# A change to a kernel

A Trainium2 kernel in raw Bass. Each change is traced through the code before it is run; then its result is given, and at the end why.

## The inputs

From the reference program:

~~~python
D_MODEL = 1024
BATCH = 1
SEQ = 1024
DEPTH = 1
POOL_WIDTH = D_MODEL // 2
POOL_WINDOWS = (2, 4, 8, 16)
POOL_GROUP = POOL_WIDTH // len(POOL_WINDOWS)
LRU_WIDTH = D_MODEL - POOL_WIDTH
LRU_HEADS = 8
LRU_HEAD_DIM = LRU_WIDTH // LRU_HEADS
CONV_WIDTH = 4
LRU_C = 8.0
MIX_WIDTH = POOL_WIDTH + LRU_WIDTH
IN_WIDTH = POOL_WIDTH + 2 * LRU_WIDTH
D_FF = ((8 * D_MODEL // 3 + 255) // 256) * 256
EPS = 1e-6
kernel_name = "hymba_pool_rglru_block"
_drawn_inputs = setup_inputs
def setup_inputs(seed: int = 0) -> dict:
    key = jax.random.key(seed)
    ks = jax.random.split(key, 24)
    f32 = jnp.float32
    def nrm(k, shape, fan_in):
        return jax.random.normal(k, shape, f32) * (fan_in ** -0.5)
    def gain(k, shape):
        return 1.0 + 0.05 * jax.random.normal(k, shape, f32)
    x = jax.random.normal(ks[0], (BATCH, SEQ, D_MODEL), f32)
    ln1_g = gain(ks[1], (DEPTH, D_MODEL))
    w_in = nrm(ks[2], (DEPTH, D_MODEL, IN_WIDTH), D_MODEL)
    pool_w = nrm(ks[3], (DEPTH, len(POOL_WINDOWS), POOL_GROUP, POOL_GROUP), POOL_GROUP)
    pool_scale = 1.0 + 0.1 * jax.random.normal(ks[4], (DEPTH, POOL_WIDTH), f32)
    conv_w = nrm(ks[5], (DEPTH, CONV_WIDTH, LRU_WIDTH), CONV_WIDTH)
    conv_b = 0.02 * jax.random.normal(ks[6], (DEPTH, LRU_WIDTH), f32)
    w_a = nrm(ks[7], (DEPTH, LRU_HEADS, LRU_HEAD_DIM, LRU_HEAD_DIM), LRU_HEAD_DIM)
    b_a = 0.02 * jax.random.normal(ks[8], (DEPTH, LRU_WIDTH), f32)
    w_i = nrm(ks[9], (DEPTH, LRU_HEADS, LRU_HEAD_DIM, LRU_HEAD_DIM), LRU_HEAD_DIM)
    b_i = 0.02 * jax.random.normal(ks[10], (DEPTH, LRU_WIDTH), f32)
    u = jax.random.uniform(ks[11], (DEPTH, LRU_WIDTH), f32, minval=0.9, maxval=0.999)
    s = u ** (1.0 / LRU_C)
    lam = jnp.log(s) - jnp.log1p(-s)
    gn_pool_g = gain(ks[12], (DEPTH, POOL_WIDTH))
    gn_lru_g = gain(ks[13], (DEPTH, LRU_WIDTH))
    w_out = nrm(ks[14], (DEPTH, MIX_WIDTH, D_MODEL), MIX_WIDTH)
    ln2_g = gain(ks[15], (DEPTH, D_MODEL))
    w_ffn_gate = nrm(ks[16], (DEPTH, D_MODEL, D_FF), D_MODEL)
    w_ffn_up = nrm(ks[17], (DEPTH, D_MODEL, D_FF), D_MODEL)
    w_ffn_down = nrm(ks[18], (DEPTH, D_FF, D_MODEL), D_FF)
    lnf_g = gain(ks[19], (D_MODEL,))
    return {"x": x, "ln1_g": ln1_g, "w_in": w_in, "pool_w": pool_w, "pool_scale": pool_scale,
            "conv_w": conv_w, "conv_b": conv_b, "w_a": w_a, "b_a": b_a, "w_i": w_i, "b_i": b_i,
            "lam": lam, "gn_pool_g": gn_pool_g, "gn_lru_g": gn_lru_g, "w_out": w_out,
            "ln2_g": ln2_g, "w_ffn_gate": w_ffn_gate, "w_ffn_up": w_ffn_up,
            "w_ffn_down": w_ffn_down, "lnf_g": lnf_g}
def setup_inputs(seed=0):
    import zlib
    import numpy as np
    out = dict(_drawn_inputs(seed))
    spreads = {}
    factors = {'b_a': 21.86, 'b_i': 8.0}
    for name, (base, spread) in spreads.items():
        noise = np.random.default_rng([zlib.crc32(name.encode()), seed]).standard_normal(out[name].shape)
        drawn = base * np.exp(spread * noise) if base else spread * noise
        out[name] = __import__('jax').numpy.asarray(drawn.astype(out[name].dtype))
    for name, factor in factors.items():
        out[name] = (out[name] * factor).astype(out[name].dtype)
    return out
~~~

## The kernel

This version passes the check below. Parts that the changes do not touch are left out, as marked.

~~~python
from contextlib import ExitStack
import concourse.bass as bass
from concourse import mybir
F32 = mybir.dt.float32
F32R = mybir.dt.float32r
ALU = mybir.AluOpType
ACT = mybir.ActivationFunctionType
P = 128
KIB = 1024
def hymba_pool_rglru_block(nc, x, ln1_g, w_in, pool_w, pool_scale, conv_w, conv_b, w_a, b_a, w_i, b_i,
                           lam, gn_pool_g, gn_lru_g, w_out, ln2_g, w_gate, w_up, w_down, lnf_g, out):
    S, D = x.shape[1], x.shape[2]
    HALF = S // 2
    TT = S // P
    KT = D // P
    GW = pool_w.shape[1] * pool_w.shape[2]
    GT = GW // P
    TAPS = conv_w.shape[1]
    HD = w_a.shape[2]
    F = w_gate.shape[2]
    FT = F // P
    NP = FT // 2
    KH = KT // 2
    PAD = 16
    WINDOWS = (2, 4, 8, 16)
    EPS = 1e-6
    LRU_C = 8.0
    COLS = list(range(GT, 2 * GT)) + list(range(GT)) + list(range(2 * GT, 3 * GT))
    NC_IN = len(COLS)
# ... lines 30 to 36 left out
    hid_ops = nc.dram_tensor("hid_ops", [NP, 7, P, HALF], F32, kind="Internal")
    with ExitStack() as ctx:
        BASE = (nc.sbuf_base + 255) // 256 * 256
        ctx.enter_context(nc.sbuf_tensor("arena", [P, 207 * 256], F32))
        def at(name, kib, shape, dt=F32):
            return nc.alloc_sbuf_tensor_at(name, shape, dt, offset=BASE + int(kib * KIB))
# ... lines 43 to 66 left out
        RING = 4
        RING_AT = (184.25, 188.25, 192.25, 112)
# ... lines 69 to 72 left out
        def blk(j):
            return 34 + 4 * j if j < 4 else 66 + 4 * (j - 4)
# ... lines 75 to 80 left out
        def part(base, first, tokens):
            return [base + 4 * (first + k) + 2 * tokens for k in range(KH)]
# ... lines 83 to 90 left out
        FREE_END = [104, 106, 108, 110, 112, 114, 184.25, 186.25, 188.25]
        EARLY, STEPS = 4, 5
        RING_H = (FREE_RAW0 + FREE_END[0:1], FREE_B11[0:4] + FREE_END[1:2], FREE_B11[4:8] + FREE_END[2:3],
# ... lines 94 to 99 left out
        DN_AT = FREE_B21 + FREE_T3 + FREE_T1 + FREE_T4 + FREE_B22 + FREE_END[5:]
        DN_ORDER = [("11", k) for k in range(NP)] + [(b, k) for k in range(NP) for b in ("22", "12")] \
# ... lines 102 to 108 left out
        ident = at("ident", 202.5, [P, P])
        vec = at("vec", 203, [P, 64])
        invp = at("invp", 203.25, [P, PAD])
        ones = at("ones", 203.375, [P, 8])
# ... lines 113 to 121 left out
        grstd = at("grstd", 205.25, [P, 2 * TT])
        sp = at("sp", 205.5, [P, 8, GT])
        dfix = at("dfix", 205.75, [P, PAD])
        early = at("early", 205.875, [P, 8])
        vrows = at("vrows", 206, [P, P])
        psum = [ctx.enter_context(nc.psum_tensor(f"bank{b}", [P, 512], F32)) for b in range(8)]
        pj, pg, pt = psum[0:4], psum[4:6], psum[6:8]
        def sem(name):
            return ctx.enter_context(nc.semaphore(name))
# ... lines 131 to 149 left out
        w_hi_ok = sem("w_hi_ok")
        exp_ok = sem("exp_ok")
        vec_ok = sem("vec_ok")
        u_ok = sem("u_ok")
        u_first_ok = sem("u_first_ok")
# ... lines 155 to 170 left out
        dve_step = sem("dve_step")
        abs_ok, decay_ok = sem("abs_ok"), sem("decay_ok")
        diag_ok = sem("diag_ok")
        var_ok = sem("var_ok")
# ... lines 175 to 211 left out
        tail_ok = sem("tail_ok")
        VEC, row = {}, 0
        for name, rows in (("conv_w", TAPS * GT), ("conv_b", GT), ("b_a", GT), ("b_i", GT), ("lam", GT),
                           ("pool_scale", GT), ("gn_pool", GT), ("gn_lru", GT)):
            VEC[name] = row
            row += rows
        NROWS = row
        def v(name, j):
            return vec[:, VEC[name] + j:VEC[name] + j + 1]
        def f32(ap):
            return ap.bitcast(F32)
        def cols(c):
            return slice(c * P, (c + 1) * P)
        def half(i):
            return slice(i * HALF, (i + 1) * HALF)
        def padded(i):
            return slice(PAD + i * HALF, PAD + (i + 1) * HALF)
# ... lines 229 to 234 left out
        PRODUCTS = ("M1", "M6", "M2", "M7", "M5", "M4", "M3")
        A_OF = {"M1": "A11", "M6": "S2", "M2": "A12", "M7": "S3", "M5": "S1", "M4": "A22", "M3": "S4"}
        CHAIN = {"M1": 0, "M2": 0, "M6": 1, "M7": 1, "M4": 1, "M5": 2, "M3": 2}
        OPENS = ("M1", "M6", "M5")
        SECOND = ("M1", "M2", "M6", "M7", "M5", "M4", "M3")
        def products(f):
            return SECOND if f == 1 else PRODUCTS
        def entry(f, pr):
            return 4 + 7 * (f - 1) + products(f).index(pr)
        NE = 4 + 7 * (FT - 1)
        ENTRIES = [(0, a) for a in ("A11", "A12", "A21", "A22")] \
            + [(f, A_OF[pr]) for f in range(1, FT) for pr in products(f)]
        T_HI = [("T3", 0), ("T2", 0), ("T1", 0), ("T3", 1), ("T2", 1), ("T1", 1), ("T4", 0), ("T4", 1)]
        def done(n):
            return n + 2 if n < 4 else 1 if n == 4 else n + 1
        def slot(n):
            return n if n < 4 else (n - 5) % RING
        def hi_of(n):
            return x_hi if n == 4 else r_hi[slot(n)]
        def lo_of(n):
            return x_lo if n == 4 else r_lo[slot(n)]
        def before(n):
            return n - 5 if n < 9 else n - 4
        WSUMS = ("S1", "S3", "S2", "S4")
        def wsum_count(f, name):
            return 4 * (f - 1) + WSUMS.index(name) + 1
        def a_block(f, name):
            g = gu_raw[f % 2]
            if name in wsum:
                return wsum[name][:]
            return {"A11": g[:, 0, 0:KH], "A12": g[:, 0, KH:KT], "A21": g[:, 1, 0:KH], "S3": g[:, 1, 0:KH],
                    "A22": g[:, 1, KH:KT]}[name]
        def chain_bank(f, c):
            return psum[(4 if f == 1 else 3 * (f % 2)) + c]
        NSTEP = 7 * NP
        DSUM_AT = {}
# ... lines 271 to 273 left out
        DSUMS = [nk for s in sorted(DSUM_AT) for nk in DSUM_AT[s]]
        DSUM_OF = {"M6": "T2", "M7": "T3", "M5": "T1", "M4": "T4"}
        def dsum_count(name, k):
            return DSUMS.index((name, k)) + 1
        D_BLOCK = {"M1": "11", "M6": "11", "M2": "21", "M7": "12", "M5": "12", "M4": "11", "M3": "22"}
        H_STORE = ("A11", "S2", "A12", "S3", "S1", "A22", "S4")
        D_QUAD = {"M6": (0, 1), "M2": (0, 0), "M7": (1, 1), "M5": (1, 1), "M4": (1, 0), "M3": (0, 1)}
        TAIL_K = range(NP - 4, NP)
        ADD_AT = {NP * (PRODUCTS.index(pr) + 1) + STEPS - 1 + m: (pr, m)
                  for pr in ("M6", "M2", "M7", "M5", "M4") for m in range(4)}
        KEEP_QUADS = ((0, 1), (1, 1), (1, 0))
        KEEP_AT = {NP + STEPS - 1: 1, NP + STEPS: 1, NP + STEPS + 1: 1, NP + STEPS + 2: 2, NP + STEPS + 3: 2,
                   NP + STEPS + 4: 2, NP + STEPS + 5: 2, NP + STEPS + 6: 1}
        FIN_ORDER = [4, 5, 6, 7, 0, 1, 2, 3]
        def quad(m, th, dh):
            return h[:, 4 * th + m, 512 * dh:512 * dh + 512]
        BATCHES = ((4, 6), (6, TT), (0, 4))
        NB = len(BATCHES)
        FIRST_PT = ((6, 7), (0, 1), (2, 3), (4, 5))
        def pt_of(n):
            return [psum[b] for b in (FIRST_PT[n] if n < 4 else (6, 7))]
        def sq_pos(n):
            return (n + 4) % TT if n < TT else n
        UNITS = [(0, 0), (1, 0), (0, 1), (1, 1)] + [(c, i) for c in range(2, NC_IN) for i in range(2)]
        def position(c, i):
            return UNITS.index((c, i))
        U_BY_ACT = [(c, i) for c, i in UNITS if i == 1 or not POOL0 <= c < GATE0]
        def u_count(c):
            return U_BY_ACT.index((c, 1)) + 1
        def after(c):
            return max(position(c, 0), position(c, 1)) + 1
        NCONST = 3 + 4 + PAD
        block = ctx.enter_context(nc.Block())
        @block.sync
        def _(sp_q):
            def load_w_in(c):
                if c >= 2:
                    sp_q.wait_ge(w_hi_ok, c - 1)
                    sp_q.wait_ge(w_lo_ok, c - 1)
                sp_q.dma_start(w_raw[:, c % 2], w_in_v[:, :, cols(COLS[c])]).then_inc(w_in_slot[c % 2], 16)
            def load_x(t):
                sp_q.dma_start(h[:, t, :], xf[cols(t), :]).then_inc(x_in[t], 16)
# ... lines 316 to 325 left out
            for name, src in (("conv_w", conv_w[0].rearrange("t (j p) -> (t j) p", p=P)),
                              ("conv_b", conv_b.rearrange("o (j p) -> (o j) p", p=P)),
                              ("b_a", b_a.rearrange("o (j p) -> (o j) p", p=P)),
                              ("b_i", b_i.rearrange("o (j p) -> (o j) p", p=P)),
                              ("lam", lam.rearrange("o (j p) -> (o j) p", p=P)),
                              ("pool_scale", pool_scale.rearrange("o (j p) -> (o j) p", p=P)),
                              ("gn_pool", gn_pool_g.rearrange("o (j p) -> (o j) p", p=P)),
                              ("gn_lru", gn_lru_g.rearrange("o (j p) -> (o j) p", p=P))):
                sp_q.dma_start(vrows[VEC[name]:VEC[name] + src.shape[0], :], src).then_inc(rows_in, 16)
            sp_q.wait_ge(zeroed, 2)
            for wt, dst in ((w_a, gate_w[0]), (w_i, gate_w[1])):
# ... lines 337 to 354 left out
            def load_gu(f):
                for w, view in enumerate((w_gate_v, w_up_v)):
                    sp_q.dma_start(gu_raw[f % 2][:, w], view[:, :, cols(f)]).then_inc(gu_in[f % 2], 16)
# ... lines 358 to 363 left out
            def put(p, name, src):
                sp_q.dma_start(hid_ops[p, H_STORE.index(name)], src).then_inc(hid_out, 16)
            def store_first(p):
                sp_q.wait_ge(hid1_ok, 2 * p + 2)
                put(p, "A11", hid[0][0][:])
                put(p, "A12", hid[1][0][:])
            def store_second(p):
                sp_q.wait_ge(hid2_ok, 2 * p + 2)
                put(p, "A22", hid[1][1][:])
                sp_q.wait_ge(hsum_ok, 4 * p + 4)
                put(p, "S1", hsum["S1"][:])
                put(p, "S3", hid[0][1][:])
                put(p, "S2", hsum["S2"][:])
                put(p, "S4", hsum["S4"][:])
# ... lines 378 to 383 left out
            def load_h(s):
                sp_q.wait_ge(r_lo_ok, entry(FT - 2, "M3") + 1)
                sp_q.wait_ge(hid_out, 16 * 7 * (s + 1))
                sp_q.dma_start(h_raw[s][:], hid_ops[s, 0]).then_inc(h_raw_in[s], 16)
            def load_dn(lo, hi):
                for j in range(lo, hi):
                    b, k = DN_ORDER[j]
                    kh, dh = int(b[0]) - 1, int(b[1]) - 1
                    row = (2 * k + kh) * P
                    sp_q.dma_start(dn[b, k][:], w_down[0, row:row + P, 512 * dh:512 * dh + 512])\
                        .then_inc(dn_in[b, k], 16)
# ... lines 395 to 420 left out
            def step(ins):
                nonlocal steps
                steps += 1
                ins.then_inc(zeroed, 1)
                pool.wait_ge(zeroed, steps)
# ... lines 426 to 436 left out
            def split_w(c):
                pool.wait_ge(w_hi_ok, c + 1)
                pool.tensor_tensor(w_lo[c % 2][:], w_raw[:, c % 2], f32(w_hi[c % 2][:]), ALU.subtract)\
                    .then_inc(w_lo_ok, 1)
# ... lines 441 to 455 left out
            def add_lru_squares(g):
                pool.wait_ge(lsq_ok, g + 1)
                if g >= 2:
                    pool.wait_ge(ssum_ok, GT - 1 + g - 1)
                pool.tensor_tensor(ssum[1][:], ssum[1][:], rg[:], ALU.add).then_inc(ssum_ok, 1)
            add_lru_squares(1)
            def nT_lo_a(m):
                pool.wait_ge(raw_ok, 2 * m + 1)
                pool.wait_ge(n_hi_ok, 2 * (TT + m) + 1)
                pool.tensor_tensor(nT_lo[:, 0:KH, cols(m)], raw[0][:, :, cols(m)], f32(nT_hi[:, 0:KH, cols(m)]),
                                   ALU.subtract).then_inc(nlo_a_ok, 1)
            def split_entry(n):
                pool.wait_ge(r_hi_ok, n + 1)
                f, name = ENTRIES[n]
                pool.tensor_tensor(lo_of(n)[:], a_block(f, name), f32(hi_of(n)[:]), ALU.subtract)\
                    .then_inc(r_lo_ok, 1)
            for n in range(4 * TT):
                pool.wait_ge(ys_hi_ok, n + 1)
                pool.tensor_tensor(ys_lo[n % 2], y[n // (2 * TT)][:, :, cols(n % TT)], f32(ys_hi[n % 2]),
                                   ALU.subtract).then_inc(ys_lo_ok, 1)
                if n == 1:
                    add_lru_squares(2)
                if n == 2:
                    add_lru_squares(3)
                if n >= 3 * TT + 4:
                    nT_lo_a(n - 3 * TT - 4)
                if n >= 4 * TT - 3:
                    split_entry(n - 4 * TT + 3)
            for m in range(4, TT):
                nT_lo_a(m)
                if m == 5:
                    split_entry(3)
            for n in range(4, NE):
                split_entry(n)
        @block.scalar
        def _(act):
            def split_w(c):
                act.wait_ge(w_in_slot[c % 2], 16 * (c // 2 + 1))
                if c >= 2:
                    act.wait_ge(proj_ok, after(c - 2))
                act.copy(w_hi[c % 2][:], w_raw[:, c % 2]).then_inc(w_hi_ok, 1)
            def nT_hi_part(n):
                for b in range(2):
                    act.wait_ge(xT_ok, 2 * n + b + 1)
                    bank = pt_of(n)[b]
                    if n >= TT:
                        act.copy(raw[b][:, :, cols(n % TT)], bank[:].rearrange("p (k n) -> p k n", k=4))\
                            .then_inc(raw_ok, 1)
                    act.copy(nT_hi[:, 4 * b:4 * b + 4, cols(n % TT)],
                             bank[:].rearrange("p (k n) -> p k n", k=4)).then_inc(n_hi_ok, 1)
            def squares(n, t, scratch):
                if sq_pos(n) > 0:
                    act.wait_ge(sq_ok, sq_pos(n))
                src_ = h[:, t, :] if n < TT or n >= 2 * TT else h[:, t, :].rearrange("p (a b) -> p a b", a=KH)
                act.activation(scratch, src_, ACT.Square, accum_out=ssq[:, n:n + 1]).then_inc(sq_ok, 1)
            def norm_sqrt(n, lo, hi):
                act.wait_ge(var_ok, n)
                act.activation(sd[:, lo:hi], var[:, lo:hi], ACT.Sqrt).then_inc(sd_ok, 1)
            def x_squares(t):
                act.wait_ge(x_in[t], 16)
                squares(t, t, sumA[:, PAD:])
            act.dma_start(g_row[:], ln1_g.to_broadcast([P, D])).then_inc(grow_in, 16)
            act.wait_ge(consts, NCONST)
            act.activation(early[:], ones[:], ACT.Sqrt)
            nT_hi_part(0)
            nT_hi_part(1)
            split_w(0)
            nT_hi_part(2)
            nT_hi_part(3)
            split_w(1)
            x_squares(4)
            x_squares(5)
            norm_sqrt(1, *BATCHES[0])
            x_squares(6)
            x_squares(7)
            norm_sqrt(2, *BATCHES[1])
            for t in range(4):
                nT_hi_part(4 + t)
                x_squares(t)
            norm_sqrt(3, *BATCHES[2])
            act.wait_ge(vT_ok, 1)
            act.copy(vec[:, 0:NROWS], pg[0][:, 0:NROWS]).then_inc(vec_ok, 1)
            act.wait_ge(bcast_ok, 1)
            act.wait_ge(xs_ok, TT)
            act.copy(rb[:], pg[1][:]).then_inc(rb_ok, 1)
            def evacuate(c, i):
                u = position(c, i)
                act.wait_ge(proj_ok, u + 1)
                if i == 0 and c >= 2:
                    if c < POOL0 + 2:
                        act.wait_ge(xc_ok, c - 1)
                    elif c < GATE0 + 2:
                        act.wait_ge(d_ok, c - 1 - POOL0)
                    else:
                        act.wait_ge(lmul_ok, c - 1 - GATE0)
                if i == 0:
                    act.wait_ge(u_first_ok, c + 1)
                if c < POOL0:
                    if i == 0 and c == 0:
                        act.wait_ge(xT_ok, 2 * TT)
                        act.wait_ge(vec_ok, 1)
                    if i == 0 and c >= 2:
                        act.wait_ge(gates_ok, 4 * (c - 1))
                        act.wait_ge(ix_ok, c - 1)
                    if i == 0:
                        src_ = ub[c % 2][:, padded(0)]
                    else:
                        src_ = pj[u % 4][:]
                        act.copy(ub[c % 2][:, padded(i)], src_)
                    act.activation(xc[c % 2][:, half(i)], src_, ACT.Identity,
                                   bias=v("conv_b", c), scale=v("conv_w", (TAPS - 1) * GT + c)).then_inc(u_ok, 1)
                elif c < GATE0:
                    if i == 1:
                        act.copy(ub[c % 2][:, padded(i)], pj[u % 4][:]).then_inc(u_ok, 1)
                else:
                    src_ = ub[c % 2][:, padded(0)] if i == 0 else pj[u % 4][:]
                    act.activation(ub[c % 2][:, padded(i)], src_, ACT.Gelu_apprx_tanh).then_inc(u_ok, 1)
            def sigmoids(j, i):
                for g, (dst, bias) in enumerate(((rg[:], "b_a"), (ig_ring[j % 2], "b_i"))):
                    n = 4 * j + 2 * i + g
                    act.wait_ge(gates_ok, n + 1)
                    if i == 0 and g == 0 and j > 0:
                        act.wait_ge(a_ok, j)
                    if i == 0 and g == 1 and j > 1:
                        act.wait_ge(scan_ok, j - 1)
                    act.activation(dst[:, half(i)], pg[n % 2][:], ACT.Sigmoid, bias=v(bias, j)).then_inc(gate_evac, 1)
            def decay(j):
                act.wait_ge(gate_evac, 4 * j + 4)
                if j == 0:
                    act.wait_ge(decay_ok, 2)
                if j > 0:
                    act.wait_ge(scan_ok, j)
                act.activation(t2, rg[:], ACT.Tanh, scale=sp[:, 6, j:j + 1]).then_inc(t2_ok, 1)
                act.activation(ag[:], rg[:], ACT.Exp, scale=sp[:, 7, j:j + 1]).then_inc(a_ok, 1)
            def root(j):
                act.wait_ge(clamp_ok, j + 1)
                act.activation(t2, t2, ACT.Sqrt).then_inc(sqrt_ok, 1)
            def pool_squares(p):
                for i in range(2):
                    w = 2 * p + i
                    act.wait_ge(poolmm_ok, w + 1)
                    if w == 0:
                        act.wait_ge(scan_ok, GT)
                    if p >= 2 and i == 0:
                        act.wait_ge(ssum_ok, p - 1)
                    dst = ssum[0] if p == 0 else rg
                    act.activation(dst[:, half(i)], pg[w % 2][:], ACT.Square, scale=v("pool_scale", p))\
                        .then_inc(psq_ok, 1)
            def lru_squares(g):
                act.wait_ge(lmul_ok, g + 1)
                if g >= 1:
                    act.wait_ge(ssum_ok, GT - 1 + g - 1)
                dst = ssum[1] if g == 0 else rg
                act.activation(dst[:], y[1][:, g, :], ACT.Square).then_inc(lsq_ok, 1)
            def split_wo(q):
                act.wait_ge(wo_in, 16 * (q + 1))
                if q == 0:
                    act.wait_ge(poolmm_ok, 2 * GT)
                elif q == 1:
                    act.wait_ge(ss_ok, 2)
                else:
                    act.wait_ge(op_ok, TT * (q - 1))
                act.copy(wo_hi[q % 2][:], wo_raw).then_inc(wo_hi_ok, 1)
            def group_sqrt(g):
                act.wait_ge(var_ok, NB + g + 1)
                act.activation(gsd[:, g * TT:(g + 1) * TT], gvar[:, g * TT:(g + 1) * TT], ACT.Sqrt).then_inc(sd_ok, 1)
            def y_hi_part(n):
                if n == 0:
                    act.wait_ge(proj_ok, 2 * (NC_IN - 1))
                    act.wait_ge(pool_y, 2 * GT)
                if n == 2 * TT:
                    act.wait_ge(lru_y, GT)
                if n >= 2:
                    act.wait_ge(op_ok, n - 1)
                act.copy(ys_hi[n % 2], y[n // (2 * TT)][:, :, cols(n % TT)]).then_inc(ys_hi_ok, 1)
            for c, i in UNITS[0:3]:
                evacuate(c, i)
            split_w(2)
            evacuate(*UNITS[3])
            split_w(3)
            act.wait_ge(abs_ok, 1)
            act.activation(sp[:, 1], sp[:, 0], ACT.Exp, scale=-1.0).then_inc(exp_ok, 1)
            sigmoids(0, 0)
            for c in range(2, NC_IN):
                if 0 <= c - 2 < GT:
                    sigmoids(c - 2, 1)
                    decay(c - 2)
                evacuate(c, 0)
                if 0 <= c - 2 < GT:
                    root(c - 2)
                if 0 <= c - POOL0 - 2 < GT:
                    pool_squares(c - POOL0 - 2)
                if c == NC_IN - 1:
                    y_hi_part(0)
                    y_hi_part(1)
                    group_sqrt(0)
                evacuate(c, 1)
                if c + 2 < NC_IN:
                    split_w(c + 2)
                if 0 <= c - 1 < GT:
                    sigmoids(c - 1, 0)
                if c - 1 >= GATE0:
                    lru_squares(c - 1 - GATE0)
                if c == NC_IN - 2:
                    split_wo(0)
            def hi_entry(n):
                f, name = ENTRIES[n]
                if name in WSUMS:
                    act.wait_ge(wsum_ok, wsum_count(f, name))
                else:
                    act.wait_ge(gu_in[f % 2], 32 * (f // 2 + 1))
                if n >= 5:
                    act.wait_ge(ent_ok, done(before(n)))
                elif n == RING - 1:
                    act.wait_ge(op_ok, 4 * TT)
                act.copy(hi_of(n)[:], a_block(f, name)).then_inc(r_hi_ok, 1)
            lru_squares(GT - 1)
            for n in range(2, 3 * TT + 1):
                y_hi_part(n)
                if n == 5:
                    split_wo(1)
                if n == 6:
                    group_sqrt(1)
                if n == TT + 1:
                    split_wo(2)
                if n == 2 * TT + 1:
                    split_wo(3)
            for m in range(TT + 4):
                if m == 4:
                    act.wait_ge(op_ok, 3 * TT)
                if m >= 4:
                    nT_hi_part(TT + m - 4)
                if m < TT - 1:
                    y_hi_part(3 * TT + m + 1)
                if 4 <= m <= 6:
                    hi_entry(m - 4)
                if 1 <= m <= TT:
                    act.wait_ge(op_evac, 3 * TT + m)
                    squares(TT + m - 1, m - 1, raw[0][:, :, 768:1024])
                    norm_sqrt(NB + 2 + m, TT + m - 1, TT + m)
                if m == TT + 1:
                    hi_entry(3)
            def silu1(f):
                p = f // 2
                if f == 0:
                    act.wait_ge(f0_ok, 1)
                    src_ = psum[0]
                else:
                    act.wait_ge(ent_ok, done(entry(f, "M2")))
                    src_ = chain_bank(f, 0)
                if p > 0:
                    act.wait_ge(hid_out, 16 * 7 * p)
                act.activation(hid[f % 2][0][:], src_[:], ACT.Silu).then_inc(silu1_ok, 1)
            def silu2(f):
                if f == 0:
                    act.wait_ge(ent_ok, done(1))
                    src_ = psum[2]
                else:
                    act.wait_ge(c12_ok, f)
                    src_ = hid[f % 2][1]
                act.activation(hid[f % 2][1][:], src_[:], ACT.Silu).then_inc(silu2_ok, 1)
            def t_hi(g, name):
                b, half_ = {"T1": (0, 0), "T3": (0, 1), "T4": (1, 0), "T2": (1, 1)}[name]
                c = slice(HALF * half_ + 256 * g, HALF * half_ + 256 * g + 256)
                act.wait_ge(t_ok, 7 + g if name == "T4" else 3 * g + {"T1": 1, "T3": 2, "T2": 3}[name])
                if name == "T4":
                    act.wait_ge(ent_ok, done(4))
                act.copy(T_hi[b][:, :, c], raw[b][:, :, c]).then_inc(t_hi_ok, 1)
            def copy_m1(f):
                if f >= 2:
                    act.wait_ge(hid1_ok, f)
                act.wait_ge(ent_ok, done(2) if f == 1 else done(entry(f, "M1")))
                act.copy(m1[:], chain_bank(f, 0)[:]).then_inc(m1_ok, 1)
# ... lines 729 to 745 left out
            def load_h(s):
                i, k = s // NP, s % NP
                if s < STEPS:
                    act.wait_ge(r_lo_ok, NE)
                else:
                    act.wait_ge(h_lo_ok, s - STEPS + 1)
                act.wait_ge(hid_out, 16 * 7 * (k + 1))
                act.dma_start(h_raw[s % STEPS][:], hid_ops[k, i]).then_inc(h_raw_in[s % STEPS], 16)
            def split_h(s):
                act.wait_ge(h_raw_in[s % STEPS], 16 * (s // STEPS + 1))
                if s >= STEPS:
                    act.wait_ge(step_ok, s - STEPS + 1)
                else:
                    act.wait_ge(ent_ok, done(entry(FT - 1, "M1")) if s < EARLY else NE)
                act.copy(h_hi[s % STEPS][:], h_raw[s % STEPS][:]).then_inc(h_hi_ok, 1)
            def split_dn(s):
                i, k = s // NP, s % NP
                pr = PRODUCTS[i]
                if pr in ("M1", "M2", "M3"):
                    act.wait_ge(dn_in[D_BLOCK[pr], k], 16)
                else:
                    act.wait_ge(dsum_ok, dsum_count(DSUM_OF[pr], k))
                if s < STEPS:
                    act.wait_ge(ent_ok, done(entry(FT - 1, "M6")) if s < EARLY else NE)
                act.copy(d_hi[s % STEPS][:], dn[D_BLOCK[pr], k][:]).then_inc(d_hi_ok, 1)
            def keep_m1(m):
                act.wait_ge(step_ok, NP)
                if m == 0:
                    act.wait_ge(hid_out, 16 * 7 * NP)
                act.copy(keep1[m][:], psum[m][:]).then_inc(keep1_ok, 1)
# ... lines 776 to 798 left out
            def first_squares(m):
                act.wait_ge(d_evac, 4 + m + 1)
                act.activation(fin_sq[:, 0:512], quad(m, 0, 0), ACT.Square, accum_out=ssq_a[:, m:m + 1])\
                    .then_inc(sq_a_ok, 1)
                act.wait_ge(sq_a_ok, m + 1)
            def last_squares(m):
                act.wait_ge(d_evac, 20 + m + 1)
                act.wait_ge(sq_ok, 2 * TT + 4 + m)
                act.activation(fin_sq[:, 0:512], quad(m, 0, 1), ACT.Square,
                               accum_out=ssq[:, 2 * TT + 4 + m:2 * TT + 5 + m]).then_inc(sq_ok, 1)
            def scale_out(j):
                t = FIN_ORDER[j]
                c = slice(0, D if j < 4 else 512)
                act.wait_ge(fin_rstd_ok, 1 if j < 4 else j - 2)
                act.wait_ge(fin_g_ok, 4 + j + 1 if j < 4 else j - 3)
                act.activation(h[:, t, c], h[:, t, c], ACT.Copy, scale=rstd[:, 2 * TT + j:2 * TT + j + 1])\
                    .then_inc(fin_act_ok, 1)
            for s in range(EARLY, NSTEP):
# ... lines 817 to 828 left out
            def last_sqrt(m):
                norm_sqrt(NB + 2 + TT + 2 + m, 2 * TT + 4 + m, 2 * TT + 5 + m)
# ... lines 831 to 848 left out
        def _(dve):
            steps = finished = 0
            def step(ins):
                nonlocal steps
                steps += 1
                ins.then_inc(dve_step, 1)
                dve.wait_ge(dve_step, steps)
            def rsqrt(var_, sd_, out_, tmp_, ready=None):
                step(dve.reciprocal(out_, sd_))
                if out_.shape[1] == 1:
                    step(dve.scalar_tensor_tensor(out=tmp_, in0=out_, scalar=var_, in1=out_, op0=ALU.mult, op1=ALU.mult))
                else:
                    step(dve.tensor_tensor(tmp_, out_, out_, ALU.mult))
                    step(dve.tensor_tensor(tmp_, tmp_, var_, ALU.mult))
                step(dve.tensor_scalar(tmp_, tmp_, -0.5, 1.5, ALU.mult, ALU.add))
                if ready is None:
                    step(dve.tensor_tensor(out_, out_, tmp_, ALU.mult))
                else:
                    nonlocal finished
                    finished += 1
                    dve.tensor_tensor(out_, out_, tmp_, ALU.mult).then_inc(ready, 1)
                    dve.wait_ge(ready, finished)
            def variance(lo, hi):
                dve.wait_ge(sq_ok, sq_pos(hi - 1) + 1)
                dve.tensor_scalar(var[:, lo:hi], ssq[:, lo:hi], 1.0 / D, EPS, ALU.mult, ALU.add).then_inc(var_ok, 1)
            def norm_rsqrt(n, lo, hi, ready=None):
                dve.wait_ge(sd_ok, n)
                rsqrt(var[:, lo:hi], sd[:, lo:hi], rstd[:, lo:hi], tmp[:, lo:hi], ready)
            def normalise(n, xs):
                if n % TT >= 2:
                    dve.wait_ge(xT_ok, 2 * (n - 1))
                if n == 0:
                    dve.wait_ge(grow_in, 16)
                if n == TT:
                    dve.wait_ge(grow_in, 32)
                    dve.wait_ge(proj_ok, 2 * NC_IN)
                if n < 4:
                    dve.wait_ge(x_in[n], 16)
                    dve.tensor_tensor(xs[n % 2][:], h[:, n, :], g_row[:], ALU.mult).then_inc(xs_ok, 1)
                else:
                    dve.scalar_tensor_tensor(out=xs[n % 2][:], in0=h[:, n % TT, :], scalar=rstd[:, n:n + 1],
                                             in1=g_row[:], op0=ALU.mult, op1=ALU.mult).then_inc(xs_ok, 1)
            def nT_lo_part(n):
                for b in range(2):
                    dve.wait_ge(n_hi_ok, 2 * n + b + 1)
                    dst = (slice(None), slice(4 * b, 4 * b + 4), cols(n % TT))
                    dve.tensor_tensor(nT_lo[dst], pt_of(n)[b][:].rearrange("p (k n) -> p k n", k=4), f32(nT_hi[dst]),
                                      ALU.subtract).then_inc(n_lo_ok, 1)
            def first_half(c):
                u = position(c, 0)
                dve.wait_ge(proj_ok, u + 1)
                dve.wait_ge(rb_ok, 1)
                dve.tensor_tensor(ub[c % 2][:, padded(0)], pj[u % 4][:], rb[:], ALU.mult).then_inc(u_first_ok, 1)
            dve.wait_ge(consts, NCONST)
            normalise(0, xc)
            normalise(1, xc)
            normalise(2, xc)
            nT_lo_part(0)
            normalise(3, xc)
            nT_lo_part(1)
            nT_lo_part(2)
            nT_lo_part(3)
            variance(*BATCHES[0])
            norm_rsqrt(1, *BATCHES[0])
            normalise(4, xc)
            normalise(5, xc)
            variance(*BATCHES[1])
            norm_rsqrt(2, *BATCHES[1])
            normalise(6, xc)
            nT_lo_part(4)
            normalise(7, xc)
            nT_lo_part(5)
            nT_lo_part(6)
            nT_lo_part(7)
            variance(*BATCHES[2])
            norm_rsqrt(3, *BATCHES[2])
            for t in range(4):
                dve.tensor_scalar(diag[:, cols(t)], ident[:], rstd[:, t:t + 1], None, ALU.mult).then_inc(diag_ok, 1)
            first_half(0)
            first_half(1)
            def softplus():
                dve.wait_ge(vec_ok, 1)
                L = vec[:, VEC["lam"]:VEC["lam"] + GT]
                dve.scalar_tensor_tensor(out=sp[:, 0], in0=L, scalar=-1.0, in1=L, op0=ALU.mult, op1=ALU.max)\
                    .then_inc(abs_ok, 1)
                dve.wait_ge(exp_ok, 1)
                e, s1, s2, acc, pos = (sp[:, k] for k in range(1, 6))
                step(dve.tensor_scalar(s1, e, 2.0, None, ALU.add))
                step(dve.reciprocal(s1, s1))
                step(dve.tensor_tensor(s1, s1, e, ALU.mult))
                step(dve.tensor_tensor(s2, s1, s1, ALU.mult))
                step(dve.tensor_scalar(acc, s2, 1.0 / 19, None, ALU.mult))
                for k in range(17, 1, -2):
                    step(dve.scalar_tensor_tensor(out=acc, in0=acc, scalar=1.0 / k, in1=s2, op0=ALU.add, op1=ALU.mult))
                step(dve.scalar_tensor_tensor(out=acc, in0=acc, scalar=1.0, in1=s1, op0=ALU.add, op1=ALU.mult))
                step(dve.tensor_scalar(pos, L, -1.0, 0.0, ALU.mult, ALU.max))
                step(dve.scalar_tensor_tensor(out=acc, in0=acc, scalar=2.0, in1=pos, op0=ALU.mult, op1=ALU.add))
                dve.tensor_scalar(sp[:, 6], acc, LRU_C / 2, None, ALU.mult).then_inc(decay_ok, 1)
                dve.tensor_scalar(sp[:, 7], acc, -LRU_C, None, ALU.mult).then_inc(decay_ok, 1)
            def convolve(j):
                dve.wait_ge(u_first_ok, j + 1)
                dve.wait_ge(u_ok, u_count(j))
                for k in range(TAPS - 1):
                    off = PAD - (TAPS - 1) + k
                    ins = dve.scalar_tensor_tensor(out=xc[j % 2][:], in0=ub[j % 2][:, off:off + S],
                                                   scalar=v("conv_w", k * GT + j), in1=xc[j % 2][:],
                                                   op0=ALU.mult, op1=ALU.add)
                    if k < TAPS - 2:
                        step(ins)
                ins.then_inc(xc_ok, 1)
            def recur(j):
                dve.wait_ge(t2_ok, j + 1)
                dve.tensor_scalar(t2, t2, 0.0, None, ALU.max).then_inc(clamp_ok, 1)
                dve.wait_ge(sqrt_ok, j + 1)
                dve.wait_ge(a_ok, j + 1)
                step(dve.scalar_tensor_tensor(out=t2, in0=ag[:], scalar=1.0, in1=t2, op0=ALU.add, op1=ALU.mult))
                dve.wait_ge(ix_ok, j + 1)
                b = ig_ring[j % 2]
                step(dve.tensor_tensor(b, b, t2, ALU.mult))
                dve.tensor_tensor_scan(y[1][:, j, :], ag[:], b, 0.0, ALU.mult, ALU.add).then_inc(scan_ok, 1)
            def window_mean(p):
                w, src = WINDOWS[p], ub[p % 2]
                dve.wait_ge(u_first_ok, POOL0 + p + 1)
                dve.wait_ge(u_ok, u_count(POOL0 + p))
                if p == 0:
                    dve.wait_ge(scan_ok, GT - 1)
                cur, nxt, other = src, sumA, sumB
                for k in range(p + 1):
                    lag = 1 << k
                    step(dve.tensor_tensor(nxt[:, PAD:], cur[:, PAD:], cur[:, PAD - lag:PAD - lag + S], ALU.add))
                    cur, nxt, other = nxt, other, nxt
                if p >= 2:
                    dve.wait_ge(poolmm_ok, 2 * (p - 1))
                d = xc[p % 2]
                step(dve.scalar_tensor_tensor(out=d[:], in0=cur[:, PAD:], scalar=1.0 / w, in1=src[:, PAD:],
                                              op0=ALU.mult, op1=ALU.subtract))
                step(dve.scalar_tensor_tensor(out=dfix[:], in0=invp[:], scalar=1.0 / w, in1=cur[:, PAD:2 * PAD],
                                              op0=ALU.max, op1=ALU.mult))
                dve.tensor_tensor(d[:, 0:PAD], dfix[:], src[:, PAD:2 * PAD], ALU.subtract).then_inc(d_ok, 1)
            def pool_output(p):
                for i in range(2):
                    w = 2 * p + i
                    dve.wait_ge(psq_ok, w + 1)
                    dve.tensor_scalar(y[0][:, p, half(i)], pg[w % 2][:], v("pool_scale", p), v("gn_pool", p),
                                      ALU.mult, ALU.mult).then_inc(pool_y, 1)
            def gate_lru(g):
                c = GATE0 + g
                dve.wait_ge(u_ok, u_count(c))
                dve.tensor_tensor(y[1][:, g, :], y[1][:, g, :], ub[c % 2][:, PAD:], ALU.mult).then_inc(lmul_ok, 1)
            def lru_gain(g):
                dve.wait_ge(lsq_ok, g + 1)
                dve.tensor_scalar(y[1][:, g, :], y[1][:, g, :], v("gn_lru", g), None, ALU.mult).then_inc(lru_y, 1)
            def split_wo(q):
                dve.wait_ge(wo_hi_ok, q + 1)
                dve.tensor_tensor(wo_lo[q % 2][:], wo_raw, f32(wo_hi[q % 2][:]), ALU.subtract).then_inc(wo_lo_ok, 1)
            def group_variance(g):
                dve.wait_ge(ss_ok, g + 1)
                dve.tensor_scalar(gvar[:, g * TT:(g + 1) * TT], pt[g][:, 0:TT], 1.0 / GW, EPS, ALU.mult, ALU.add)\
                    .then_inc(var_ok, 1)
            def group_rsqrt(g):
                dve.wait_ge(sd_ok, NB + g + 1)
                t = slice(g * TT, (g + 1) * TT)
                rsqrt(gvar[:, t], gsd[:, t], grstd[:, t], tmp[:, 0:TT])
# ... lines 1012 to 1033 left out
            def add_projection(n):
                m, ch, g = n % TT, (n // TT) % 2, n // (2 * TT)
                dst = h[:, m, ch * 512:(ch + 1) * 512]
                dve.wait_ge(op_ok, n + 1)
                dve.scalar_tensor_tensor(out=dst, in0=pj[n % 4][:], scalar=grstd[:, g * TT + m:g * TT + m + 1],
                                         in1=dst, op0=ALU.mult, op1=ALU.add).then_inc(op_evac, 1)
# ... lines 1040 to 1052 left out
            def nT_lo_b(m):
                dve.wait_ge(raw_ok, 2 * m + 2)
                dve.wait_ge(n_hi_ok, 2 * (TT + m) + 2)
                dve.tensor_tensor(nT_lo[:, KH:KT, cols(m)], raw[1][:, :, cols(m)], f32(nT_hi[:, KH:KT, cols(m)]),
                                  ALU.subtract).then_inc(nlo_b_ok, 1)
            T_LO = [(t, g) for t in ("T2", "T3", "T1", "T4") for g in range(2)]
            def t_part(g, half_):
                return slice(HALF * half_ + 256 * g, HALF * half_ + 256 * g + 256)
            def t_sums(g):
                s1, s2 = t_part(g, 0), t_part(g, 1)
                dve.wait_ge(nlo_a_ok, 6 + 2 * g)
                dve.wait_ge(nlo_b_ok, 6 + 2 * g)
                dve.tensor_tensor(raw[0][:, :, s1], raw[0][:, :, s2], raw[0][:, :, s1], ALU.subtract).then_inc(t_ok, 1)
                dve.wait_ge(t_ok, 3 * g + 1)
                dve.tensor_tensor(raw[0][:, :, s2], raw[1][:, :, s2], raw[0][:, :, s2], ALU.subtract).then_inc(t_ok, 1)
                dve.tensor_tensor(raw[1][:, :, s2], raw[1][:, :, s2], raw[0][:, :, s1], ALU.subtract).then_inc(t_ok, 1)
            def t4_sums():
                dve.wait_ge(t_ok, 6)
                for g in range(2):
                    s1, s2 = t_part(g, 0), t_part(g, 1)
                    dve.tensor_tensor(raw[1][:, :, s1], raw[1][:, :, s1], raw[1][:, :, s2], ALU.subtract)\
                        .then_inc(t_ok, 1)
            def t_lo(name, g):
                b, half_ = {"T1": (0, 0), "T3": (0, 1), "T4": (1, 0), "T2": (1, 1)}[name]
                c = t_part(g, half_)
                dve.wait_ge(t_hi_ok, T_HI.index((name, g)) + 1)
                dve.tensor_tensor(T_lo[b][:, :, c], raw[b][:, :, c], f32(T_hi[b][:, :, c]), ALU.subtract)\
                    .then_inc(t_lo_ok, 1)
# ... lines 1081 to 1108 left out
            def hidden1(f):
                dve.wait_ge(silu1_ok, f + 1)
                if f == 0:
                    dve.wait_ge(f0_ok, 2)
                    up = psum[1]
                else:
                    dve.wait_ge(c21_ok, f)
                    up = m1
                dst = hid[f % 2][0][:]
                dve.tensor_tensor(dst, dst, up[:], ALU.mult).then_inc(hid1_ok, 1)
            def hidden2(f):
                dve.wait_ge(silu2_ok, f + 1)
                if f == 0:
                    dve.wait_ge(ent_ok, done(3))
                    up = psum[3]
                else:
                    dve.wait_ge(c22_ok, f)
                    up = u3
                dst = hid[f % 2][1][:]
                dve.tensor_tensor(dst, dst, up[:], ALU.mult).then_inc(hid2_ok, 1)
            def hidden_sums(p):
                a11, a12, a21, a22 = hid[0][0][:], hid[1][0][:], hid[0][1][:], hid[1][1][:]
                dve.wait_ge(hid1_ok, 2 * p + 2)
                dve.wait_ge(hid2_ok, 2 * p + 2)
                if p > 0:
                    dve.wait_ge(hid_out, 16 * 7 * p)
                dve.tensor_tensor(hsum["S1"][:], a21, a22, ALU.add).then_inc(hsum_ok, 1)
                dve.tensor_tensor(a21, a11, a21, ALU.subtract).then_inc(hsum_ok, 1)
                dve.wait_ge(hsum_ok, 4 * p + 1)
                dve.tensor_tensor(hsum["S2"][:], hsum["S1"][:], a11, ALU.subtract).then_inc(hsum_ok, 1)
                dve.wait_ge(hsum_ok, 4 * p + 3)
                dve.tensor_tensor(hsum["S4"][:], a12, hsum["S2"][:], ALU.subtract).then_inc(hsum_ok, 1)
            def split_h(s):
                dve.wait_ge(h_hi_ok, s + 1)
                dve.tensor_tensor(h_lo[s % STEPS][:], h_raw[s % STEPS][:], f32(h_hi[s % STEPS][:]), ALU.subtract)\
                    .then_inc(h_lo_ok, 1)
            def split_dn(s):
                i, k = s // NP, s % NP
                dve.wait_ge(d_hi_ok, s + 1)
                dve.tensor_tensor(d_lo[s % STEPS][:], dn[D_BLOCK[PRODUCTS[i]], k][:], f32(d_hi[s % STEPS][:]),
                                  ALU.subtract).then_inc(d_lo_ok, 1)
# ... lines 1150 to 1213 left out
            def add_keep():
                nonlocal keeps
                m, (th, dh) = keeps // 3, KEEP_QUADS[keeps % 3]
                keeps += 1
                dve.wait_ge(step_ok, NP)
                dve.tensor_tensor(quad(m, th, dh), psum[m][:], quad(m, th, dh), ALU.add).then_inc(keep_ok, 1)
# ... lines 1220 to 1232 left out
            def gain_first(m):
                dve.wait_ge(grow_in, 48)
                dve.wait_ge(sq_a_ok, m + 1)
                dve.tensor_tensor(quad(m, 0, 0), quad(m, 0, 0), g_row[:, 0:512], ALU.mult).then_inc(fin_g_ok, 1)
            def gain_whole(j):
                t = FIN_ORDER[j]
                dve.wait_ge(sq_ok, 2 * TT + j + 1)
                dve.tensor_tensor(h[:, t, :], h[:, t, :], g_row[:], ALU.mult).then_inc(fin_g_ok, 1)
            def last_variance(m):
                n = 2 * TT + 4 + m
                dve.wait_ge(var_a_ok, 1)
                dve.wait_ge(sq_ok, n + 1)
                dve.tensor_scalar(var[:, n:n + 1], ssq[:, n:n + 1], 1.0 / D, var_a[:, m:m + 1], ALU.mult, ALU.add)\
                    .then_inc(var_ok, 1)
            def last_scale(m):
                n = 2 * TT + 4 + m
                norm_rsqrt(NB + 2 + TT + 2 + m, n, n + 1, fin_rstd_ok)
                dve.scalar_tensor_tensor(out=quad(m, 0, 1), in0=quad(m, 0, 1), scalar=rstd[:, n:n + 1],
                                         in1=g_row[:, 512:1024], op0=ALU.mult, op1=ALU.mult).then_inc(fin_ok, 1)
# ... lines 1252 to 1288 left out
        def _(pe):
            def three_pass(bank, pairs, between=()):
                n = len(pairs)
                for k, (s_hi, s_lo, m_hi, m_lo) in enumerate(pairs):
                    pe.matmul(bank, s_lo, m_hi, start=(k == 0), stop=False)
                    pe.matmul(bank, s_hi, m_lo, start=False, stop=False)
                    ins = pe.matmul(bank, s_hi, m_hi, start=False, stop=(k == n - 1))
                    if k in between:
                        between[k]()
                return ins
            def transposes(n, xs):
                pe.wait_ge(xs_ok, n + 1)
                for b in range(2):
                    if n == TT:
                        pe.wait_ge(var_ok, NB + 2)
                    if 4 <= n <= TT:
                        pe.wait_ge(n_lo_ok, b + 1 if n == 4 else 2 * (n - 1) + b + 1)
                    elif n > TT:
                        pe.wait_ge(n_hi_ok, 2 * (n - 1) + b + 1)
                    for k in range(4):
                        ins = pe.transpose(pt_of(n)[b][:, cols(k)], xs[n % 2][:, cols(4 * b + k)], ident[:])
                    ins.then_inc(xT_ok, 1)
# ... lines 1311 to 1325 left out
            def gates(j, i):
                if i == 0:
                    pe.wait_ge(xc_ok, j + 1)
                for g in range(2):
# ... lines 1330 to 1332 left out
                    if n == 0:
                        pe.wait_ge(vec_ok, 1)
                        pe.wait_ge(rb_ok, 1)
                        pe.wait_ge(small_in, 16 * 5)
                    pe.matmul(pg[n % 2][:], gate_w[g][:, j], xc[j % 2][:, half(i)], start=True, stop=True)\
                        .then_inc(gates_ok, 1)
            def pool_product(p):
                pe.wait_ge(d_ok, p + 1)
                for i in range(2):
                    w = 2 * p + i
                    if p == 0:
                        pe.wait_ge(gate_evac, 4 * GT - 1 + i)
                    else:
                        pe.wait_ge(pool_y, w - 1)
                    pe.matmul(pg[w % 2][:], pool_ws[:, p], xc[p % 2][:, half(i)], start=True, stop=True)\
                        .then_inc(poolmm_ok, 1)
            def group_sums(g):
                pe.wait_ge(ssum_ok, (GT - 1) * (g + 1))
                for m in range(TT):
                    ins = pe.matmul(pt[g][:, m:m + 1], ssum[g][:, cols(m)], ones[:, 0:1], start=True, stop=True)
                ins.then_inc(ss_ok, 1)
# ... lines 1354 to 1376 left out
            def broadcast_roots():
                pe.wait_ge(diag_ok, 4)
                pe.matmul(pg[1][:], ones_sq[:], diag[:], start=True, stop=True).then_inc(bcast_ok, 1)
# ... lines 1380 to 1399 left out
            def product(bank, pairs, opens, closes):
                n = len(pairs)
                for j, (s_hi, s_lo, m_hi, m_lo) in enumerate(pairs):
                    pe.matmul(bank, s_lo, m_hi, start=(opens and j == 0), stop=False, skip_group_check=True)
                    pe.matmul(bank, s_hi, m_lo, start=False, stop=False, skip_group_check=True)
                    ins = pe.matmul(bank, s_hi, m_hi, start=False, stop=(closes and j == n - 1),
                                    skip_group_check=True)
                return ins
            def b_block(name, k):
                if name[0] == "T":
                    b, t = {"T1": (0, 0), "T3": (0, 1), "T4": (1, 0), "T2": (1, 1)}[name]
                    return T_hi[b][:, k, half(t)], T_lo[b][:, k, half(t)]
                kk, t = (int(name[1]) - 1) * KH + k, int(name[2]) - 1
                return nT_hi[:, kk, half(t)], nT_lo[:, kk, half(t)]
            def weight_tile(n, k):
                return hi_of(n)[:, k], lo_of(n)[:, k]
            B_OF = {"M1": "B11", "M6": "T2", "M2": "B21", "M7": "T3", "M5": "T1", "M4": "T4", "M3": "B22"}
# ... lines 1417 to 1482 left out
            def down_pair(s, m):
                j = s % STEPS
                return h_hi[j][:, cols(m)], h_lo[j][:, cols(m)], d_hi[j][:], d_lo[j][:]
# ... lines 1486 to 1514 left out
_INS = ["x", "ln1_g", "w_in", "pool_w", "pool_scale", "conv_w", "conv_b", "w_a", "b_a", "w_i", "b_i", "lam",
        "gn_pool_g", "gn_lru_g", "w_out", "ln2_g", "w_ffn_gate", "w_ffn_up", "w_ffn_down", "lnf_g"]
def kernel(**inputs):
# ... lines 1518 to 1522 left out
    for name in _INS:
        a = np.ascontiguousarray(inputs[name])
        arrays[f"in_{name}"] = a
        args.append(nc.dram_tensor(f"in_{name}", a.shape, mybir.dt.from_np(a.dtype), kind="ExternalInput").ap())
    shape = inputs["x"].shape
    args.append(nc.dram_tensor("out_dram", shape, F32, kind="ExternalOutput").ap())
# ... lines 1529 to 1532 left out
~~~

## The check

Each version is built for the chip and then run in the instruction-level simulator with its race detector on. The run must end, and the outputs must be finite and agree with the reference within bounds. A version can fail by a data race, a semaphore race, a deadlock, NaN or inf, wrong values, a read of memory that it has not written, or a refusal by the build. The simulator fills memory that was never written with NaN and refuses most reads of bytes that still belong to an earlier tile.

## Change 1, to the kernel above

~~~diff
--- before.py
+++ after.py
@@ -633,8 +633,6 @@
             split_w(2)
             evacuate(*UNITS[3])
             split_w(3)
-            act.wait_ge(abs_ok, 1)
-            act.activation(sp[:, 1], sp[:, 0], ACT.Exp, scale=-1.0).then_inc(exp_ok, 1)
             sigmoids(0, 0)
             for c in range(2, NC_IN):
                 if 0 <= c - 2 < GT:
~~~

### Trace

1. The single hunk, in the scalar queue's setup between `split_w(3)` and `sigmoids(0, 0)`, removes two lines: `act.wait_ge(abs_ok, 1)` and `act.activation(sp[:, 1], sp[:, 0], ACT.Exp, scale=-1.0).then_inc(exp_ok, 1)`. Touched: semaphores `abs_ok` and `exp_ok`, and the SBUF columns `sp[:, 0]` (read) and `sp[:, 1]` (written). `sp` has shape `[P, 8, GT]` with GT = 512 / 128 = 4.

2. What goes with the removed block. The wait on `abs_ok` ordered the Exp after the vector write of `sp[:, 0]`. The increment was the one that took `exp_ok` from 0 to 1. The data was e = exp(-|lam|) in `sp[:, 1]`.

3. Who still waits on `exp_ok`? In `softplus()` on the vector queue: `dve.wait_ge(exp_ok, 1)`, directly after the `scalar_tensor_tensor` that increments `abs_ok`. This line is unchanged by the diff.

4. Does any other instruction increment `exp_ok`? The name is declared at `exp_ok = sem("exp_ok")`. In the printed scalar, vector, gpsimd and tensor code, the only `.then_inc(exp_ok, 1)` is the removed one. Portions of each queue are left out. Before the change, the wait value 1 is met by one increment, and a second producer of the same semaphore would make the removed line's ordering meaningless, since the wait guards a read of `sp[:, 1]` that this Exp alone is shown writing. The printed lines therefore leave `exp_ok` at 0 for the whole run.

5. Is `softplus()` actually called? The call sits in the omitted vector lines (1012 to 1033 hold the main sequence). Its effect is required by printed lines: `decay(0)` on the scalar queue has `act.wait_ge(decay_ok, 2)`, and both printed increments of `decay_ok` are the last two instructions of `softplus()`, writing `sp[:, 6]` and `sp[:, 7]`. If it is called, the vector queue stops at `exp_ok`; if it were not called, `decay(0)` would stop at `decay_ok`. Either way something waits for ever.

6. Following the stall by queue. Vector: it has issued `first_half(0)` and `first_half(1)`, then reaches softplus, where `abs_ok` becomes 1 and `wait_ge(exp_ok, 1)` holds with the semaphore at 0. An engine's queue is its own instruction stream, so no later vector instruction passes that wait. The `step` calls, `decay_ok` and whatever vector work follows never run.

7. Scalar: after `split_w(3)` it goes on to `sigmoids(0, 0)`, which waits on `gates_ok` 1 for g = 0. The tensor engine's `gates(0, 0)` waits `xc_ok` 1, which comes from `convolve(0)` on the vector queue. Whether `convolve(0)` stands before or after `softplus()` is in omitted lines. If after, scalar halts at `gates_ok`. If before, scalar proceeds through `sigmoids(0, 0)`, then c = 2: `sigmoids(0, 1)`, then `decay(0)`, with `gate_evac` at 4 and then `decay_ok` 2, which never arrives. Both orders stop scalar no later than `decay(0)`.

8. Could the stall be met later than a different fault? A question is whether stale `sp[:, 1]` would be read as NaN: the first reader is `step(dve.tensor_scalar(s1, e, 2.0, None, ALU.add))`, which sits behind the `exp_ok` wait, so the unwritten bytes are never read. No uninitialised read happens first.

9. Could it be a race? The removed Exp was the only printed writer of `sp[:, 1]`, and the removed wait protected only its own read of `sp[:, 0]`. The next scalar instruction, the Sigmoid, reads `pg` under its `gates_ok` wait and takes its bias from `vec`, which scalar's own copy wrote; scalar's `evacuate(0, 0)` already holds `act.wait_ge(vec_ok, 1)`. Nothing in the remaining scalar order depended on `abs_ok`.

10. Does the build object? `abs_ok` is incremented with no waiter, which is no illegal operand, and `exp_ok` is waited on with no incrementer. The Trainium skill lists an unsatisfiable set of semaphore waits as a usual cause of a kernel-level hang; it does not say that a build rejects one. Either detection, at build or at run, would fail the check.

11. Weighing: the only fault is the vector queue's wait on `exp_ok`, certain on every schedule, since no printed producer remains and the unwritten `sp[:, 1]` lies behind it. The forecast is a hang, with scalar stuck at `gates_ok` or `decay_ok` behind the vector queue.

Verdict before the run: it deadlocks (chance of passing: 2 in 100).

### Result

The version deadlocked.

~~~text
DeadlockException: Deadlock detected!
simulate(): machine quiescent with 30 timeline(s) still parked — deadlock:
  core 0 I-1113: parked on SemWait { wait: SyncWait { sync_type: semaphore, id: 203, ant_name: Some("decay_ok"), wait_mode: sem_ge_imm, wait_value: Some(2), wait_reg: None }, receive_overhead_ns: 8 }
  core 0 I-241: parked on SemWait { wait: SyncWait { sync_type: semaphore, id: 177, ant_name: Some("w_hi_ok"), wait_mode: sem_ge_imm, wait_value: Some(5), wait_reg: None }, receive_overhead_ns: 0 }
  core 0 I-2881: parked on SemWait { wait: SyncWait { sync_type: semaphore, id: 178, ant_name: Some("exp_ok"), wait_mode: sem_ge_imm, wait_value: Some(1), wait_reg: None }, receive_overhead_ns: 7 }
[cut]
~~~

## Why change 1 failed

Another version passed the same check. Against the failing version:

~~~diff
--- before.py
+++ after.py
@@ -538,6 +538,8 @@
             act.wait_ge(bcast_ok, 1)
             act.wait_ge(xs_ok, TT)
             act.copy(rb[:], pg[1][:]).then_inc(rb_ok, 1)
+            act.wait_ge(abs_ok, 1)
+            act.activation(sp[:, 1], sp[:, 0], ACT.Exp, scale=-1.0).then_inc(exp_ok, 1)
             def evacuate(c, i):
                 u = position(c, i)
                 act.wait_ge(proj_ok, u + 1)
@@ -922,13 +924,15 @@
             norm_rsqrt(3, *BATCHES[2])
             for t in range(4):
                 dve.tensor_scalar(diag[:, cols(t)], ident[:], rstd[:, t:t + 1], None, ALU.mult).then_inc(diag_ok, 1)
+            dve.wait_ge(vec_ok, 1)
+            L0 = vec[:, VEC["lam"]:VEC["lam"] + GT]
+            dve.scalar_tensor_tensor(out=sp[:, 0], in0=L0, scalar=-1.0, in1=L0, op0=ALU.mult, op1=ALU.max)\
+                .then_inc(abs_ok, 1)
             first_half(0)
             first_half(1)
             def softplus():
                 dve.wait_ge(vec_ok, 1)
                 L = vec[:, VEC["lam"]:VEC["lam"] + GT]
-                dve.scalar_tensor_tensor(out=sp[:, 0], in0=L, scalar=-1.0, in1=L, op0=ALU.mult, op1=ALU.max)\
-                    .then_inc(abs_ok, 1)
                 dve.wait_ge(exp_ok, 1)
                 e, s1, s2, acc, pos = (sp[:, k] for k in range(1, 6))
                 step(dve.tensor_scalar(s1, e, 2.0, None, ALU.add))
~~~

The change removes the Exp whose `.then_inc(exp_ok, 1)` is the only increment of that semaphore in the printed code, while `softplus()` on the vector queue still has `dve.wait_ge(exp_ok, 1)`. The message shows I-2881 parked on `exp_ok` with wait value 1. The two printed increments of `decay_ok` stand at the end of `softplus()`, behind that wait, so the scalar queue's `act.wait_ge(decay_ok, 2)` in `decay(0)` parks too: I-1113. That scalar stop also holds back later scalar work; the park on `w_hi_ok` with value 5 likely follows, since the fifth increment belongs to `split_w(4)`, issued after `decay(0)` in the trip c = 2.

Hunk 1 of the repair puts the wait and the Exp back, earlier on the scalar queue, which supplies the increment and the write of `sp[:, 1]`. Hunk 2 moves the producer of `abs_ok` ahead of `first_half(0)`, so that the restored wait is fed early. This cures the fault.

The deciding rule is in the code: a wait needs an increment that reaches its value. The Trainium skill's page on debugging hangs names an unsatisfiable set of semaphore waits as a usual cause, so a chip would hang as well (not run).

The trace in hindsight. The forecast was right. Steps 3 to 5 decided it: the wait on `exp_ok` stays, its only printed increment goes, and `decay(0)` depends on `softplus()`. Step 4 rested partly on left-out lines for the absence of another producer; the park on `exp_ok` settles that. Step 5 left open whether `softplus()` is called; I-2881 on `exp_ok` shows that it is. Step 7 left open whether scalar halts at `gates_ok` or `decay_ok`; I-1113 settles `decay_ok` with value 2, so `convolve(0)` was not held behind the stall. Step 11's "stuck at `gates_ok` or `decay_ok`" narrows accordingly. Step 4's false words are "would make the removed line's ordering meaningless": a second increment that lands after the Exp would leave that ordering whole; only one that can land before it would let the wait at 1 pass too early.

To carry over. When an edit removes an instruction that increments a semaphore, search every queue for waits on that semaphore and confirm that another increment still reaches the waited value.
